# A change to a kernel

A Trainium2 kernel in raw Bass. Each change is traced through the code before it is run; then its result is given, and at the end why.

## The inputs

From the reference program:

~~~python
D_MODEL = 1024
BATCH = 1
SEQ = 256
DEPTH = 1
NSA_WIDTH = D_MODEL // 2
POOL_WIDTH = D_MODEL // 4
SGU_WIDTH = D_MODEL // 4
MIX_WIDTH = NSA_WIDTH + POOL_WIDTH + SGU_WIDTH
NSA_HEADS = 8
NSA_KV_GROUPS = 2
HEADS_PER_GROUP = NSA_HEADS // NSA_KV_GROUPS
HEAD_DIM = NSA_WIDTH // NSA_HEADS
KV_WIDTH = NSA_KV_GROUPS * HEAD_DIM
GATE_WIDTH = NSA_HEADS * 3
CMP_STRIDE = 16
CMP_LEN = 2 * CMP_STRIDE
CMP_HIDDEN = 2 * HEAD_DIM
SEL_BLOCK = 64
SEL_TOPK = 16
N_LOCAL_SEL = 2
SEL_RATIO = SEL_BLOCK // CMP_STRIDE
SEL_AGG = (1.0, 2.0, 2.0, 2.0, 1.0)
FORCE_SCORE = 1e9
WINDOW = 512
Q_BLOCK = 128
REL_BUCKETS = 32
REL_MAX_DIST = 1024
POOL_WINDOWS = (2, 4, 8, 16)
POOL_GROUPS = len(POOL_WINDOWS)
POOL_CH = POOL_WIDTH // POOL_GROUPS
SGU_GROUPS = 4
SGU_CH = SGU_WIDTH // SGU_GROUPS
SGU_CHUNK = 128
IN_WIDTHS = (NSA_WIDTH, KV_WIDTH, KV_WIDTH, KV_WIDTH, KV_WIDTH, KV_WIDTH, KV_WIDTH,
             GATE_WIDTH, POOL_WIDTH, SGU_WIDTH, SGU_WIDTH)
MEM_LEN = 256
def setup_inputs(seed=0):
    out = dict(first_inputs(seed))
    for name, value in second_inputs(seed + 1).items():
        if name != "x":
            out[name + "_2"] = value
    return out
def setup_inputs(seed=0):
    import zlib
    import numpy as np
    out = dict(_drawn_inputs(seed))
    spreads = {}
    factors = {'cmp_b1': 8.0,
     'cmp_b2': 8.0,
     'sgu_norm_b': 8.0,
     'conv_b': 6.794,
     'norm_mix_2': 5.807,
     'gdn_norm_2': 8.0,
     'dsa_q_norm_2': 8.0,
     'dsa_k_norm_2': 8.0,
     'conv_dw_b_2': 8.0,
     'conv_ln_g_2': 64.0,
     'conv_ln_b_2': 43.938,
     'norm_mem_2': 8.0,
     'norm_cross_2': 8.0,
     'xa_q_norm_2': 8.0,
     'xa_k_norm_2': 8.0,
     'norm_mlp_2': 15.185}
    for name, (base, spread) in spreads.items():
        noise = np.random.default_rng([zlib.crc32(name.encode()), seed]).standard_normal(out[name].shape)
        drawn = base * np.exp(spread * noise) if base else spread * noise
        out[name] = __import__('jax').numpy.asarray(drawn.astype(out[name].dtype))
    for name, factor in factors.items():
        out[name] = (out[name] * factor).astype(out[name].dtype)
    return out
~~~

## The kernel

This version passes the check below. Parts that the changes do not touch are left out, as marked.

~~~python
from contextlib import ExitStack
import numpy as np
import concourse.bass as bass
from concourse import mybir
F32 = mybir.dt.float32
F32R = mybir.dt.float32r
ALU = mybir.AluOpType
ACT = mybir.ActivationFunctionType
AX = mybir.AxisListType.X
P = 128
SEQ = 256
TT = SEQ // P
# ... lines 13 to 16 left out
HEADS = 8
GROUPS = 2
HG = HEADS // GROUPS
HEAD_ORDER = tuple(g * HG + i for i in range(HG) for g in range(GROUPS))
DK = 64
CMP_STRIDE = 16
CMP_LEN = 32
NCMP = SEQ // CMP_STRIDE - 1
# ... lines 25 to 51 left out
    at, out = 0, {}
# ... lines 53 to 56 left out
PAR, NPAR = columns([
    ("gains", 8 * KD), ("cmp_pos", 2 * CMP_PAIRS), ("cmp_b1", 2), ("cmp_w2", 128), ("cmp_b2k", 1),
    ("cmp_b2v", 128), ("relb", HEADS), ("pool_w", 128), ("pool_scale", 2), ("sgu_g", 256), ("sgu_b", 256),
# ... lines 60 to 72 left out
GAIN = {n: i for i, n in enumerate(["mix", "memkv", "mem", "ffn", "mix2", "mem2", "cross", "mlp"])}
def shape_constants():
# ... lines 75 to 79 left out
    row, col = i[:, None], i[None, :]
    same = row // CHUNK == col // CHUNK
# ... lines 82 to 96 left out
    for g, w in enumerate(POOL_WINDOWS):
# ... lines 98 to 123 left out
def plan():
    tiles = []
# ... lines 126 to 128 left out
    tiles.extend((n,) for n in ("q0", "q1", "bias_row", "kcvc", "kskw", "vsvw", "gates", "pool", "u", "v", "cmp_h", "cmp_kv"))
# ... lines 130 to 135 left out
    tiles.extend(("cmp_pT", t) for t in range(TT))
    tiles.extend(("pT", t, h) for h in range(HEADS) for t in range(TT))
# ... lines 138 to 145 left out
    tiles.extend((n,) for n in ("ug0", "ug1", "cq", "ck", "abw", "ab", "dq", "dqi", "dk"))
# ... lines 147 to 157 left out
    tiles.extend((n, t) for n in ("kA", "vA", "kk", "qk") for t in range(TT))
# ... lines 159 to 165 left out
    tiles.extend((n, t) for n in ("gu", "gw") for t in range(TT))
# ... lines 167 to 200 left out
def block_kernel(nc, a, out):
    ctx = ExitStack()
    with ctx:
# ... lines 204 to 225 left out
        accs = [ctx.enter_context(nc.psum_tensor(f"acc{b}", [P, 512], F32)) for b in range(4)]
        bias_rows_dram = nc.dram_tensor("bias_rows_scratch", [HEADS, DIST_COLS], F32, kind="Internal").ap()
# ... lines 228 to 231 left out
        def cut(at, *shape):
            n = int(np.prod(shape))
            assert at + n <= ARENA
            v = arena[:, at:at + n]
            if len(shape) == 1:
                return v
            names = "abcd"[:len(shape)]
            return v.rearrange(f"p ({' '.join(names)}) -> p {' '.join(names)}", **dict(zip(names, shape)))
# ... lines 240 to 250 left out
        tiles, units, fills = plan()
        TILE = {n: i for i, n in enumerate(tiles)}
        UNIT = {n: i for i, n in enumerate(units)}
        FILL = {n: i for i, n in enumerate(fills)}
        tile_full = sem("tile_full")
        tile_read = [sem(f"tile_read{b}") for b in range(NB)]
        acc_full = sem("acc_full")
# ... lines 258 to 264 left out
        def drained(name):
            return tile_read[TILE[name] % NB], TILE[name] // NB + 1
        def reader(name):
            return tile_read[TILE[name] % NB]
        def acc(name):
            return accs[FILL[name] % 4]
        def acc_filled(name):
            return acc_full, FILL[name] + 1
        def acc_drained(name):
            return acc_read, FILL[name] + 1
# ... lines 275 to 281 left out
        SPLIT = {u: i for i, u in enumerate(split_units)}
# ... lines 283 to 292 left out
        ACTS = {n: i for i, n in enumerate(act_parts)}
# ... lines 294 to 298 left out
        LOWS = {n: i for i, n in enumerate(n for n in act_parts if n not in low_drains)}
# ... lines 300 to 310 left out
            return slot_of(name).rearrange(
                f"p s ({' '.join(names)}) -> p s {' '.join(names)}", **dict(zip(names, shape)))
        def loaded(name):
            return unit_loaded[UNIT[name] % RING], 16 * (UNIT[name] // RING + 1)
        params_in = sem("params_in")
        consts_in = sem("consts_in")
        first_params_in = sem("first_params_in")
        first_consts_in = sem("first_consts_in")
        x_in = [sem(f"x_in{t}") for t in range(TT)]
        mem_in = sem("mem_in")
        hots_in = sem("hots_in")
        bias_rows_out = sem("bias_rows_out")
        bias_tile_in = sem("bias_tile_in")
        gain_in = sem("post_gain_in")
        shifted_in = sem("kv_shifted_in")
        squares = sem("squares_summed")
        rstd_ready = sem("rstd_ready")
        normed = sem("x_normed_ready")
        x_done = sem("x_updated")
        blocks_ready = sem("cmp_blocks_ready")
        scored = sem("scores_biased")
        neg_max = sem("neg_max_ready")
        exped = sem("exp_done")
        weighed = sem("probs_weighed")
        sgu_stat = sem("sgu_stats_ready")
        sgu_rstd = sem("sgu_rstd_ready")
        sgu_normed = sem("sgu_normed_ready")
        masked_ws = sem("sgu_weights_masked")
        pooled = sem("pool_diff_ready")
        cmp_biases = sem("cmp_bias_ready")
        dve_chain = sem("dve_chain")
        act_chain = sem("act_chain")
        pool_chain = sem("pool_chain")
        gated = sem("ffn_gated")
        gate_act = sem("ffn_gate_act")
        tap2 = sem("ffn_tap2")
        out_done = sem("out_done")
        heads_done = sem("heads_attended")
        across_sq = sem("across_squares_ready")
        across_done = sem("across_normed")
        row_squares = sem("row_squares_ready")
        row_roots = {tag: sem(f"row_roots_{tag}") for tag in ("l", "xk", "o")}
        scaled_o = sem("gdn_o_scaled")
        level_masked = sem("level_masked")
        first_invT = sem("first_invT_ready")
        xq_squares = sem("xq_squares_ready")
        mem2_in = sem("mem2_in")
        tap3 = sem("gdn_last_tap")
        silu_done = sem("gdn_silu_done")
        idx_sum = sem("index_scores_summed")
        idx_causal = sem("index_scores_causal")
        picked = sem("topk_picked")
        dmask_ready = sem("dsa_mask_ready")
        d_max = sem("dsa_neg_max")
        d_exp = sem("dsa_exp_done")
        d_weighed = sem("dsa_probs_weighed")
        softplus_ln = sem("softplus_ln_ready")
        decay_sum = sem("decay_summed")
        decay_exp = sem("decay_exps_ready")
        rows_ready = sem("gate_rows_ready")
        gamma_diff = sem("gamma_exponents")
        gamma_exp = sem("gamma_exp_done")
        gamma_ready = sem("gammas_masked")
        kb_ready = sem("kb_ready")
        qe_ready = sem("qe_ready")
        v_news = sem("v_new_ready")
        conv_out = sem("conv31_done")
        conv_out_low = sem("conv31_first_half_done")
        conv_sq_ready = sem("ln_squares_ready")
        conv_norm = sem("ln_normed")
        conv_mix = sem("conv_mix_ready")
        x_max = sem("cross_neg_max")
        x_weighed = sem("cross_probs_weighed")
        relu_sq = sem("mlp_squared")
        relu_high = sem("mlp_square_high")
        mix_tail = sem("mix_tail_ready")
        qT = cut(0, 4, SEQ)
        toeplitz = cut(1024, HEADS, SEQ)
# ... lines 389 to 395 stand in the diff
        cmp_kT = cut(6656, NCMP)
        cmp_v = cut(6672, P)
        gates = cut(6800, TT, HEADS, 3)
        cmp_bias = cut(6848, TT, HEADS, NCMP)
        cmp_p = cut(7088, TT, HEADS, 32)
        cmp_pT = cut(7600, GROUPS, SEQ)
        soft = cut(8112, TT, 3, HEADS, 4)
        bias_rows = cut(8304, 384)
        probs = [[cut(8704 + (2048 if t else 0) + h * (512 if t else 256), 2, P * (t + 1)) for h in range(HEADS)]
                 for t in range(TT)]
        uT = cut(14848, 2, SEQ)
        v_n = cut(15360, TT, SEQ)
        v_g = cut(15872, TT, SEQ)
        kmT = cut(16384, KD, SEQ)
        vm = cut(18432, TT, D)
        hots = cut(16384, DIST_COLS)
        pool_a = cut(17408, 2, 272)
        pool_b = cut(17952, 2, 272)
        pool_c = cut(18496, 2, 272)
        pool_s = cut(19040, 2, SEQ)
        pool_d = cut(19552, 2, SEQ)
        qmT = cut(0, KD, SEQ)
        mprobs = [cut(2048 + 1024 * t, MEM_HEADS, SEQ) for t in range(TT)]
        mprobsT = cut(24576, MEM_HEADS, TT, SEQ)
        msoft = small[:, 0:TT * 3 * MEM_HEADS].rearrange("p (t k h) -> p t k h", t=TT, k=3)
        conv = [cut(512 * i, 2, SEQ) for i in range(3)]
        act_g = [cut(1536 + 256 * i, SEQ) for i in range(2)]
        prod = [cut(2048 + 256 * i, SEQ) for i in range(2)]
        prod_s = [cut_split(16384 + 512 * i, 2, SEQ) for i in range(4)]
        at_rest = cut_split(4096, 2, KD, SEQ)
        act_s = {"mix": (cut_split(12800, KD, SEQ), cut_split(24576, KD, SEQ)),
                 "memkv": (cut_split(24576, KD, SEQ), cut_split(3072, KD, SEQ)),
                 "mix2": (cut_split(24576, KD, SEQ), cut_split(7168, KD, SEQ))}
        act_s.update({stage: (at_rest[:, 0], at_rest[:, 1]) for stage in
                      ("out", "mem", "wo", "ffn", "out2", "cross", "xwo", "mlp")})
        slot_of_unit, held_before, in_slot = {}, {}, {}
        phases = ((SPLIT_INPUTS, (None, 20480, 8704)), (("mk", "mv"), (None, 20480)),
                  (("out", "mq", "wo", "up", "down"), (None, 20480, 12288, 8192)),
                  (SPLIT_INPUTS_2 + ("qkv", "z"), (None, 20480)),
                  (("out2", "xq", "xwo", "m1", "m2"), (None, 12352, 20480, 8192)))
        for kinds, slots in phases:
            phase_units = [u for u in split_units if (u if isinstance(u, str) else u[0]) in kinds]
            for i, u in enumerate(phase_units):
                at = slots[i % len(slots)]
                slot_of_unit[u] = extra_slot.rearrange("p (s n) -> p s n", s=2) if at is None else cut_split(at, 2, 2048)
                overlapping = [v for v, where in in_slot.items() if where == at or None not in (where, at)
                               and abs(where - at) < 4096]
                held_before[u] = max(overlapping, key=split_units.index) if overlapping else None
                in_slot[u] = at
        def slot_of(name):
            return slot_of_unit[name]
        cqT = cut(0, 2, SEQ)
        ckvT = cut(512, SEQ)
        kidxT = cut(768, SEQ)
        dqT = cut(1024, 2, SEQ)
        dqiT = cut(1536, 2, SEQ)
        dkT = cut(2048, SEQ)
        dv = cut(19576, TT, DK)
        dsq = cut(2432, 2, SEQ)
        dsk = cut(2944, SEQ)
        w_idx = cut(3968, TT, 4)
        ab_cols = small[:, 0:TT * 8].rearrange("p (t n) -> p t n", t=TT)
        top8 = cut(3976, TT, 8)
        dsoft = cut(19704, TT, 2, DSA_HEADS)
        idx_score = [cut(4096 + 256 * t, P * (t + 1)) for t in range(TT)]
        dmask = [cut(4608 + 256 * t, P * (t + 1)) for t in range(TT)]
        relu_l = [[cut(5120 + 1024 * t + 512 * par, 2, P * (t + 1)) for par in range(2)] for t in range(TT)]
        dprobs = [cut(at, DSA_HEADS, P * (t + 1)) for t, at in enumerate((19720, 25600))]
        dprobsT = [cut(4096, 2, TT, SEQ), cut(20480, 2, TT, SEQ)]
        gate_s = cut(10240, 2, SEQ)
        y_pad = cut(10752, 2, CONV_TAPS - 1 + SEQ)
        conv_y = cut(11328, 2, SEQ)
        conv_sq = cut(11840, 2, SEQ)
        conv_term = [cut(9216 + SEQ * i, SEQ) for i in range(2)]
        qkv = cut(12352, 12, SEQ)
        zT = cut(16448, GDN_HEADS, SEQ)
        gate_rows = cut(15424, 4, SEQ)
        row_tmp = cut(17472, 2, SEQ)
# ... lines 474 to 499 left out
        ACROSS = {n: i for i, n in enumerate(chunk2)}
# ... lines 501 to 504 left out
        STATI = {n: i for i, n in enumerate(STATS)}
# ... lines 506 to 508 left out
        hT_free = {"mix": None, "memkv": full(("v",)), "mem": acc_filled(("mv", 3)), "ffn": full(("mq", 3))}
        hT_free.update({"mix2": full(("up", FFN_PAIRS - 1)), "mem2": full(("z", 1)), "cross": acc_filled(("xv", 1)),
# ... lines 511 to 522 left out
        for u in units:
# ... lines 524 to 526 left out
            if last_unit[product] == u:
                LAST_OF_UNIT[u] = acc_filled((product, 1 if product == "xv" else 3))
# ... lines 529 to 602 left out
        def _(pool):
# ... lines 604 to 623 left out
            pool.dma_start(bias_rows_dram[:, 0:384], bias_rows[0:HEADS, :]).then_inc(bias_rows_out, 16)
            pool.wait_ge(bias_rows_out, 16)
            pool.dma_start(toeplitz, bass.AP(tensor=bias_rows_dram.tensor, offset=bias_rows_dram.offset,
                                             ap=[[1, P], [DIST_COLS, HEADS], [1, SEQ]])).then_inc(bias_tile_in, 16)
# ... lines 628 to 636 left out
            for g, w in enumerate(POOL_WINDOWS):
                dst = spare[g]
                link(pool.tensor_tensor(dst[:, :, 16:272], src[:, :, 16:272], src[:, :, 16 - w // 2:272 - w // 2], ALU.add))
                half = slice(64 * (g % 2), 64 * (g % 2) + 64)
# ... lines 641 to 695 left out
            for level in range(LEVELS):
                if level == 1:
                    pool.wait_ge(*full(("do",)))
                elif level == 2:
# ... lines 700 to 708 left out
        def _(act):
# ... lines 710 to 714 left out
            def square(name, views):
                if STATI[name]:
                    act.wait_ge(squares, STATI[name])
                for j, v in enumerate(views):
# ... lines 719 to 749 left out
            for i in range(2):
                name = (f"q{i}",)
                drain(name, qT[:, 2 * i:2 * i + 2, :], halves(name), scale=DK ** -0.5).then_inc(reader(name), 1)
# ... lines 753 to 757 left out
            for g in range(GROUPS):
                src = kcvcT[DK * g:DK * g + DK]
                act.dma_start(pairs[0:DK, :, g, :], src).then_inc(shifted_in, 16)
                act.dma_start(pairs[DK:P, :, g, 0:SEQ - 1], src[:, :, 1:SEQ]).then_inc(shifted_in, 16)
# ... lines 762 to 764 left out
            drain(("vsvw",), values.rearrange("p j t d -> p t j d"),
# ... lines 766 to 783 left out
            for t in range(TT):
                for h in HEAD_ORDER:
                    n += 1
                    act.wait_ge(neg_max, n + t + 1)
                    if h == 0:
                        for hh in range(HEADS):
                            ins = act.activation(cmp_p[:, t, hh, 0:NCMP], cmp_p[:, t, hh, 0:NCMP], ACT.Exp,
# ... lines 791 to 801 left out
            for t in range(TT):
                for half in range(2):
                    f = ("mv", 2 * t + half)
                    act.wait_ge(*acc_filled(f))
                    act.activation(vm[:, t, 512 * half:512 * half + 512], acc(f)[:, :], ACT.Copy).then_inc(acc_read, 1)
# ... lines 807 to 811 left out
            for i in range(2):
                act.wait_ge(*acc_filled(("o", i)))
            act.wait_ge(mix_tail, 1)
            act.wait_ge(*drained(("pool_out",)))
            for c in MIX_ORDER:
                high_mix("out", c, mixT[:, 2 * c:2 * c + 2, :] if c >= 2 else
                         acc(("o", c))[:, :].rearrange("p (c t) -> p c t", c=2))
            high_parts(upto(("mq", 1)))
            def post_squares(product, stage):
                for t in range(TT):
                    act.wait_ge(*acc_filled((product, 2 * t + 1)))
                    square((stage, t), [acc((product, 2 * t + half))[:, :] for half in range(2)])
# ... lines 824 to 835 left out
            m = HEADS * TT + TT
# ... lines 837 to 1019 left out
            for t in range(TT):
                act.wait_ge(*acc_filled(("xv", t)))
                act.activation(xv[:, t, :], acc(("xv", t))[:, :], ACT.Copy).then_inc(acc_read, 1)
# ... lines 1023 to 1071 left out
        def _(dve):
# ... lines 1073 to 1083 left out
            def drain_norm(stage):
# ... lines 1085 to 1088 left out
                def low_rows(t, half):
                    high, low = act_s[stage]
                    at = slice(4 * half, 4 * half + 4), slice(P * t, P * t + P)
# ... lines 1092 to 1118 left out
            dve.tensor_copy(bias_rows[0:HEADS, :], bank(("bias_row",))[0:HEADS, 0:384]).then_inc(reader(("bias_row",)), 1)
# ... lines 1120 to 1122 left out
            for kv in range(2):
                for g in range(GROUPS):
                    v = pairs[:, kv, g, :].rearrange("p (c j e) -> p j c e", j=8, e=2)
                    for hi in range(2):
                        ins = dve.tensor_tensor(blocks[:, kv, 8 * hi:8 * hi + 8, g, :], v[:, :, hi:hi + NCMP, 0],
                                                pos[:, kv, 8 * hi:8 * hi + 8].unsqueeze(2).broadcast_to([P, 8, NCMP]), ALU.add)
# ... lines 1129 to 1141 left out
            name = ("cmp_kv",)
            dve.wait_ge(*full(name))
            dve.tensor_scalar(cmp_kT, bank(name)[:, 0:NCMP], parc("cmp_b2k"), None, ALU.add)
            for j in range(4):
                rows_j = slice(32 * j, 32 * j + NCMP)
                ins = dve.tensor_tensor(cmp_v[rows_j, :], bank(name)[rows_j, 64:64 + P], parc("cmp_b2v")[rows_j, :], ALU.add)
            ins.then_inc(reader(name), 1)
            scale_rows("memkv", lambda t: xn[:, t, :])
            dve.memset(cmp_bias[:, 0, :, :], MASKED).then_inc(cmp_biases, 1)
            dve.wait_ge(bias_tile_in, 16)
            dve.wait_ge(cmp_biases, 1)
            for t in range(TT):
                first = P * t + P - CMP_LEN
                n = first // CMP_STRIDE + 1
                dve.tensor_copy(cmp_bias[:, t, :, 0:n], toeplitz[:, :, 0:first + 1:CMP_STRIDE][:, :, ::-1]
                                ).then_inc(cmp_biases, 1)
            dve.wait_ge(cmp_biases, 3)
            for t in range(TT):
                if t == 0:
                    dve.memset(cmp_p.rearrange("p t h c -> p (t h c)"), 0.0).then_inc(scored, 1)
                    dve.wait_ge(scored, 1)
                for g in range(GROUPS):
                    name = ("cmp_s", t, g)
                    hs = slice(HG * g, HG * g + HG)
                    dve.wait_ge(*full(name))
                    dve.tensor_tensor(cmp_p[:, t, hs, 0:NCMP],
                                      bank(name)[:, 0:HG * NCMP].rearrange("p (h c) -> p h c", h=HG),
                                      cmp_bias[:, t, hs, :], ALU.add).then_inc(reader(name), 1)
                dve.wait_ge(*drained(name))
                link(dve.tensor_reduce(soft[:, t, 0, :, 0], cmp_p[:, t, :, 0:NCMP], AX, ALU.max))
                dve.tensor_scalar(soft[:, t, 0, :, 0], soft[:, t, 0, :, 0], MASKED / 2, -1.0, ALU.max, ALU.mult
                                  ).then_inc(neg_max, 1)
                for h in HEAD_ORDER:
                    name = ("s", t, h)
                    n = P * (t + 1)
                    dve.wait_ge(*full(name))
                    dve.tensor_tensor(probs[t][h], bank(name)[:, 0:2 * n].rearrange("p (j s) -> p j s", j=2),
                                      toeplitz[:, h, 0:n][:, ::-1].unsqueeze(1).broadcast_to([P, 2, n]), ALU.add
                                      ).then_inc(reader(name), 1)
                    dve.wait_ge(*drained(name))
                    dve.tensor_reduce(soft[:, t, 0, h, 1:3], probs[t][h], AX, ALU.max, negate=True).then_inc(neg_max, 1)
                low_parts(upto(("mk", 0)) + t)
            name = ("pool_out",)
            dve.wait_ge(*full(name))
            dve.tensor_tensor(mixT[:, 4:6, :], bank(name)[:, :].rearrange("p (c t) -> p c t", c=2),
                              parc("pool_scale").unsqueeze(2).broadcast_to([P, 2, SEQ]), ALU.mult).then_inc(reader(name), 1)
            name = ("sgu_out",)
            dve.wait_ge(*full(name))
            for c in range(2):
                ins = dve.tensor_tensor(mixT[:, 6 + c, :].rearrange("p (t i) -> p t i", t=TT),
                                        bank(name)[:, SEQ * c:SEQ * c + SEQ].rearrange("p (t i) -> p t i", t=TT),
                                        parc("sgu_bias")[:, P * c:P * c + P].unsqueeze(1).broadcast_to([P, TT, P]), ALU.add)
            ins.then_inc(reader(name), 1)
            dve.wait_ge(*drained(name))
            dve.wait_ge(*drained(("u",)))
            dve.tensor_tensor(mixT[:, 6:8, :], mixT[:, 6:8, :], uT, ALU.mult).then_inc(mix_tail, 1)
            drain_norm("memkv")
            low_parts(upto(("mk", 2)))
            for t in range(TT):
                dve.wait_ge(exped, (HEADS + 1) * (t + 1))
                den = soft[:, t, 1, :, 0:3]
                link(dve.tensor_scalar(den, den, 1.0, None, ALU.max))
                link(dve.reciprocal(den, den))
                link(dve.tensor_tensor(den, den, gates[:, t, :, :], ALU.mult))
                dve.tensor_tensor(cmp_p[:, t, :, 0:NCMP], cmp_p[:, t, :, 0:NCMP],
                                  den[:, :, 0:1].broadcast_to([P, HEADS, NCMP]), ALU.mult).then_inc(weighed, 1)
                for h in range(HEADS):
                    dve.tensor_tensor(probs[t][h], probs[t][h],
                                      den[:, h, 1:3].unsqueeze(2).broadcast_to([P, 2, P * (t + 1)]), ALU.mult
                                      ).then_inc(weighed, 1)
                    if h % 4 == 3:
                        low_parts(upto(("mk", 3)) + 2 * t + h // 4)
            low_parts(upto(("mv", 3)))
            for t in range(TT):
                name = ("cmp_pT", t)
                dve.wait_ge(*full(name))
                dve.tensor_copy(cmp_pT[:, :, P * t:P * t + P], bank(name)[:, 0:SEQ].rearrange("p (g t) -> p g t", g=GROUPS)
                                ).then_inc(reader(name), 1)
# ... lines 1220 to 1233 stand in the diff
                dve.wait_ge(gain_in, 16 * n_gain)
                for t in range(TT):
                    dve.wait_ge(rstd_ready, STATI[(stage, t)] + 1)
                    for half in range(2):
                        c = slice(512 * half, 512 * half + 512)
                        dve.scalar_tensor_tensor(out=xn[:, t, c], in0=acc((product, 2 * t + half))[:, :],
                                                 scalar=stat((stage, t)), in1=post_gain[:, c], op0=ALU.mult,
                                                 op1=ALU.mult).then_inc(acc_read, 1)
                    dve.wait_ge(*acc_drained((product, 2 * t + 1)))
                    dve.tensor_tensor(x[:, t, :], x[:, t, :], xn[:, t, :], ALU.add).then_inc(x_done, 1)
                    dve.wait_ge(x_done, 2 * (n_gain - 1) + t + 1)
            def low_mix(product, c, src):
                dve.wait_ge(*high_there(("mix", product, c)))
                high, low = act_s[product]
                return dve.tensor_tensor(low[:, 2 * c:2 * c + 2, :], src, high[:, 2 * c:2 * c + 2, :], ALU.subtract)
            for c in MIX_ORDER:
                low_mix("out", c, mixT[:, 2 * c:2 * c + 2, :] if c >= 2 else
                        acc(("o", c))[:, :].rearrange("p (c t) -> p c t", c=2)
                        ).then_inc(acts_low if c >= 2 else acc_read, 1)
            low_parts(upto(("mq", 1)))
            post_norm("out", "out_post", 1)
            scale_rows("mem", lambda t: x[:, t, :], upto(("mq", 2)))
            drain_norm("mem")
            low_parts(upto(("wo", 0)))
            for t in range(TT):
                for hp in range(2):
                    dve.wait_ge(*full(("ms", t, hp)))
                    dve.tensor_reduce(msoft[:, t, 0, 2 * hp:2 * hp + 2],
                                      bank(("ms", t, hp))[:, :].rearrange("p (h s) -> p h s", h=2), AX, ALU.max,
                                      negate=True).then_inc(neg_max, 1)
            for t in range(TT):
                for hp in range(2):
                    dve.wait_ge(*drained(("ms", t, hp)))
                    den = msoft[:, t, 1, 2 * hp:2 * hp + 2]
                    link(dve.reciprocal(den, den))
                    dve.tensor_tensor(mprobs[t][:, 2 * hp:2 * hp + 2, :], mprobs[t][:, 2 * hp:2 * hp + 2, :],
                                      den.unsqueeze(2).broadcast_to([P, 2, SEQ]), ALU.mult).then_inc(weighed, 1)
            for t in range(TT):
                for hp in range(2):
                    name = ("mpT", t, hp)
                    dve.wait_ge(*full(name))
                    dve.tensor_copy(mprobsT[:, 2 * hp:2 * hp + 2, :, P * t:P * t + P],
                                    bank(name)[:, :].rearrange("p (h s t) -> p h s t", h=2, s=TT)
                                    ).then_inc(reader(name), 1)
            low_parts(upto(("wo", 2)))
            for c in range(4):
                low_mix("wo", c, bank(("mo", c))[:, :].rearrange("p (c t) -> p c t", c=2)).then_inc(reader(("mo", c)), 1)
            low_parts(upto(("up", 1)))
            post_norm("wo", "wo_post", 2)
            scale_rows("ffn", lambda t: x[:, t, :], upto(("up", 2)))
            drain_norm("ffn")
            cw = parc("conv_w").rearrange("p (j g w) -> p j g w", g=2, w=3)
            def taps(j):
                name = ("up", j)
                dve.wait_ge(tap2, j + 1)
                for s in (1, 2):
                    for g in range(2):
                        c = conv[j % 3][:, g, s:SEQ]
                        ins = dve.scalar_tensor_tensor(out=c, in0=bank(name)[:, SEQ * g:SEQ * g + SEQ - s],
                                                       scalar=cw[:, j, g, 2 - s:3 - s], in1=c, op0=ALU.mult, op1=ALU.add)
                    if s == 1:
                        link(ins)
                ins.then_inc(reader(name), 1)
            def gate_times_value(j):
                dve.wait_ge(gate_act, j + 1)
                if j >= 4:
                    dve.wait_ge(unit_spent, SPENT[("down", (j - 4) // 2)])
                dve.tensor_tensor(prod_s[j % 4][:, 0, :], act_g[j % 2], conv[j % 3][:, 1, :], ALU.mult)
                link(dve.tensor_tensor(prod[j % 2], act_g[j % 2], conv[j % 3][:, 1, :], ALU.mult))
                dve.tensor_tensor(prod_s[j % 4][:, 1, :], prod[j % 2], prod_s[j % 4][:, 0, :], ALU.subtract
                                  ).then_inc(gated, 1)
            for j in range(FFN_PAIRS + 1):
                if j < FFN_PAIRS:
                    low_parts(min(upto(("up", j)) + ffn_ahead(j), last_down))
                    taps(j)
                    low_parts(min(before(("up", j + 1)) + ffn_ahead(j + 1), last_down))
                if j >= 1:
                    gate_times_value(j - 1)
# ... lines 1312 to 1530 left out
            for n in range(NCHUNK):
                t, r = n // 2, slice(CHUNK * (n % 2), CHUNK * (n % 2) + CHUNK)
# ... lines 1533 to 1571 left out
            def add_product(product):
                for t in range(TT):
                    for half in range(2):
                        f = (product, 2 * t + half)
                        c = slice(512 * half, 512 * half + 512)
                        dve.wait_ge(*acc_filled(f))
                        dve.tensor_tensor(x[:, t, c], acc(f)[:, :], x[:, t, c], ALU.add).then_inc(acc_read, 1)
# ... lines 1579 to 1623 left out
        def _(pe):
# ... lines 1625 to 1661 left out
            def split_matmul(out, lhs, rhs, start, stop):
                for n, (p, q) in enumerate(((0, 0), (0, 1), (1, 0))):
# ... lines 1664 to 1684 left out
            def split_product_unit(unit, first, last, lhs):
                pe.wait_ge(low_ready, SPLIT[unit] + 1)
                w = split_weights(unit, 2, D)
                for kk in range(2):
                    for t in range(TT):
                        for half in range(2):
                            ins = split_matmul(acc((unit[0], 2 * t + half))[:, :], lambda p: lhs(p, kk, t),
                                               lambda p: w[:, p, kk, 512 * half:512 * half + 512], first and kk == 0,
                                               last and kk == 1)
                            if last and kk == 1:
                                ins.then_inc(acc_full, 1)
                if not last:
                    ins.then_inc(unit_spent, 1)
            def split_product(name, order):
                open_product(name)
                for n, c in enumerate(order):
# ... lines 1701 to 1705 left out
            def open_product(product):
                if FILL[(product, 0)]:
                    pe.wait_ge(acc_read, FILL[(product, 0)])
# ... lines 1709 to 1718 left out
            pe.matmul(ps[0:HEADS, 0:384], relb, hots[0:REL_BUCKETS + 1, P:DIST_COLS], start=True, stop=True).then_inc(tile_full, 1)
# ... lines 1720 to 1729 left out
            split_tall(("v",), "v", "mix")
            ps = open_tile(("cmp_h",))
            pe.wait_ge(blocks_ready, 1)
            for kv, u in enumerate(("cmp_w1k", "cmp_w1v")):
                pe.wait_ge(*loaded(u))
                w = weights(u, CMP_PAIRS, P)
                for j in range(CMP_PAIRS):
                    ins = pe.matmul(ps[:, 32 * kv:32 * kv + 30], w[:, j, :],
                                    blocks[:, kv, j, :, :].rearrange("p g c -> p (g c)"),
                                    start=(j == 0), stop=(j == CMP_PAIRS - 1))
            ins.then_inc(tile_full, 1)
            ps = open_tile(("cmp_kv",))
            pe.wait_ge(*drained(("cmp_h",)))
            w2 = parc("cmp_w2").rearrange("p (v d) -> p v d", v=2)
            for g in range(GROUPS):
                pe.matmul(ps[DK * g:DK * g + DK, 0:NCMP], w2[:, 0, :], cmp_hT[:, 0, NCMP * g:NCMP * g + NCMP],
                          start=True, stop=True)
            for j in range(4):
                for g in range(GROUPS):
                    ins = pe.matmul(ps[32 * j:32 * j + NCMP, 64 + DK * g:64 + DK * g + DK],
                                    cmp_hT[:, 1, NCMP * g:NCMP * g + NCMP], w2[:, 1, :], start=True, stop=True)
            ins.then_inc(tile_full, 1)
            def head_rows(h):
                return slice(DK * (h // HG), DK * (h // HG) + DK)
            for u in ("q0", "q1", "kskw", "vsvw", "cmp_kv"):
                pe.wait_ge(*drained((u,)))
            for t in range(TT):
                for g in range(GROUPS):
                    ps = open_tile(("cmp_s", t, g))
                    for i in range(HG):
                        ins = pe.matmul(ps[:, NCMP * i:NCMP * i + NCMP], qT[head_rows(HG * g), i, P * t:P * t + P],
                                        cmp_kT[head_rows(HG * g), :], start=True, stop=True)
                    ins.then_inc(tile_full, 1)
                for h in HEAD_ORDER:
                    ps = open_tile(("s", t, h))
                    n = P * (t + 1)
                    pe.matmul(ps[:, 0:2 * n].rearrange("p (j s) -> p j s", j=2), qT[head_rows(h), h % HG, P * t:P * t + P],
                              keysT[head_rows(h), :, 0:n], start=True, stop=True).then_inc(tile_full, 1)
            ps = open_tile(("pool_out",))
            pe.wait_ge(pooled, 1)
            pw = parc("pool_w").rearrange("p (c d) -> p c d", c=2)
            for g in range(4):
                r = slice(64 * (g % 2), 64 * (g % 2) + 64)
                ins = pe.matmul(ps[r, SEQ * (g // 2):SEQ * (g // 2) + SEQ], pw[r, g // 2, :], pool_d[r, g // 2, :],
                                start=True, stop=True)
            ins.then_inc(tile_full, 1)
            ps = open_tile(("sgu_out",))
            pe.wait_ge(sgu_normed, TT)
            pe.wait_ge(masked_ws, 1)
            wsT = parc("sgu_wT").rearrange("p (h t) -> p h t", h=4)
            for h in range(4):
                for t in range(TT):
                    at = SEQ * (h // 2) + P * t
                    ins = pe.matmul(ps[64 * (h % 2):64 * (h % 2) + 64, at:at + P], v_n[:, t, 64 * h:64 * h + 64],
                                    wsT[:, h, :], start=True, stop=True)
            ins.then_inc(tile_full, 1)
            norm_T("memkv", 2)
            drained_norm("memkv")
            pair_of_chunks(("mk", 0), ("mk", 0))
            rows_split("memkv")
            for c in range(1, 4):
                split_pair(("mk", c), "memkv")
            open_product("mv")
            for i in range(4):
                split_product_unit(("mv", i), i == 0, i == 3,
                                   lambda p, kk, t: act_s["memkv"][p][:, 2 * i + kk, P * t:P * t + P])
            for t in range(TT):
                pe.wait_ge(weighed, 1 + t * (HEADS + 1))
                ps = open_tile(("cmp_pT", t))
                for g in range(GROUPS):
                    ins = pe.transpose(ps[:, P * g:P * g + P],
                                       cmp_p[:, t, HG * g:HG * g + HG, :].rearrange("p h c -> p (h c)"), ident)
                ins.then_inc(tile_full, 1)
            def probs_T(h):
                for t in range(TT):
                    pe.wait_ge(weighed, 1 + t * (HEADS + 1) + h + 1)
                    ps = open_tile(("pT", t, h))
                    for j in range(2):
                        for s in range(t + 1):
# ... lines 1809 to 1836 stand in the diff
            pair_of_chunks(("mq", 0), ("mq", 0))
            rows_split("mem")
            for c in range(1, 4):
                split_pair(("mq", c), "mem")
            for c in range(4):
                pe.wait_ge(*drained(("mk", c)))
                pe.wait_ge(*drained(("mq", c)))
            for t in range(TT):
                for hp in range(2):
                    ps = open_tile(("ms", t, hp))
                    for j in range(2):
                        h = 2 * hp + j
                        for dd in range(2):
                            ins = pe.matmul(ps[:, SEQ * j:SEQ * j + SEQ], qmT[:, 2 * h + dd, P * t:P * t + P],
                                            kmT[:, 2 * h + dd, :], start=(dd == 0), stop=(dd == 1))
                    ins.then_inc(tile_full, 1)
            for t in range(TT):
                for hp in range(2):
                    pe.wait_ge(weighed, TT * (HEADS + 1) + 2 * t + hp + 1)
                    ps = open_tile(("mpT", t, hp))
                    for j in range(2):
                        for s in range(TT):
                            at = P * (2 * j + s)
                            ins = pe.transpose(ps[:, at:at + P], mprobs[t][:, 2 * hp + j, P * s:P * s + P], ident)
                    ins.then_inc(tile_full, 1)
            pe.wait_ge(*acc_drained(("mv", 3)))
            for c in range(4):
                if c % 2 == 0:
                    for t in range(TT):
                        pe.wait_ge(*drained(("mpT", t, c // 2)))
                ps = open_tile(("mo", c))
                for dd in range(2):
                    for s in range(TT):
                        ins = pe.matmul(ps[:, SEQ * dd:SEQ * dd + SEQ], vm[:, s, SEQ * c + P * dd:SEQ * c + P * dd + P],
                                        mprobsT[:, c, s, :], start=(s == 0), stop=(s == TT - 1))
                ins.then_inc(tile_full, 1)
            split_product("wo", range(4))
            norm_T("ffn", 6)
            drained_norm("ffn")
            open_product("down")
            for j in range(FFN_PAIRS + DOWN_LAG):
                if j == 0:
                    pair_of_chunks(("up", 0), ("up", 0))
                    rows_split("ffn")
                elif j < FFN_PAIRS:
                    split_pair(("up", j), "ffn")
                if j >= DOWN_LAG and j % 2 == 1:
                    i = (j - DOWN_LAG) // 2
                    pe.wait_ge(gated, 2 * i + 2)
                    split_product_unit(("down", i), i == 0, i == FFN_PAIRS // 2 - 1,
                                       lambda p, kk, t: prod_s[(2 * i + kk) % 4][:, p, P * t:P * t + P])
            def across_sum(tag):
                pe.wait_ge(across_sq, ACROSS[tag] + 1)
                ps = open_tile(("across", tag))
                sq = chunk2[tag][1]
                if tag == "dk":
                    ins = pe.matmul(ps[:, 0:SEQ], conc("block_ones"), sq, start=True, stop=True)
                else:
                    ones = conc("block_ones") if tag == "dq" else conc("ones")
                    ins = pe.matmul(ps[:, :], ones, sq.rearrange("p c t -> p (c t)"), start=True, stop=True)
                ins.then_inc(tile_full, 1)
            norm_T("mix2", 8)
            drained_norm("mix2")
            pair_of_chunks(("ug0",), "ug0")
            rows_split("mix2")
            split_pair(("ug1",), "mix2", "ug1")
            split_pair(("cq",), "mix2", "cq")
            split_pair(("ck",), "mix2", "ck")
            ps = open_tile(("abw",))
            pe.wait_ge(*loaded("ab"))
            for t in range(TT):
                ins = tall(ps[:, 12 * t:12 * t + 12], weights("ab", KD, 12), 0, 12, t)
            ins.then_inc(tile_full, 1)
            ps = open_tile(("ab",))
            pe.wait_ge(*drained(("abw",)))
            for n in range(2):
                for t in range(TT):
                    at = SEQ * n + P * t
                    ins = pe.transpose(ps[0:4, at:at + P], ab_cols[:, t, 4 * n:4 * n + 4], ident)
# ... lines 1916 to 1929 left out
            pe.matmul(ps[0:DK, 0:SEQ], w_kvb[:, 0:DK], ckvT, start=True, stop=True)
            pe.matmul(ps[DK:P, 0:SEQ], w_kvb[:, 0:DK], ckvT, start=True, stop=True)
            for t in range(TT):
                ins = pe.matmul(ps[:, SEQ + DK * t:SEQ + DK * t + DK], ckvT[:, P * t:P * t + P], w_kvb[:, DK:P],
# ... lines 1934 to 1938 left out
            for t in range(TT):
                for par in range(2):
# ... lines 1941 to 1943 left out
                    r = slice(DK * par, DK * par + DK)
# ... lines 1945 to 1980 left out
            for t in range(TT):
                for par in range(2):
                    ps = open_tile(("dl", t, par))
                    n = P * (t + 1)
                    r = slice(DK * par, DK * par + DK)
# ... lines 1986 to 2047 left out
            for j in range(2):
                for par in range(2):
                    o = ps[DK * par:DK * par + DK, SEQ * j:SEQ * j + SEQ]
# ... lines 2051 to 2055 left out
            pe.wait_ge(acc_read, FILL[("xv", 0)])
            value_steps = [(i, kk, t) for i in range(2) for kk in range(4) for t in range(TT)]
            def cross_values(n):
                for i, kk, t in value_steps[:n]:
                    if kk == 0 and t == 0:
                        pe.wait_ge(*loaded(("xv", i)))
                    ins = pe.matmul(acc(("xv", t))[:, :], hT[:, 4 * i + kk, P * t:P * t + P],
                                    weights(("xv", i), 4, 512)[:, kk, :], start=(i == 0 and kk == 0),
                                    stop=(i == 1 and kk == 3))
                    if i == 1 and kk == 3:
                        ins.then_inc(acc_full, 1)
                    elif kk == 3 and t == 1:
# ... lines 2068 to 2099 left out
            for n in range(NCHUNK):
                t, lo = n // 2, CHUNK * (n % 2)
                r = slice(lo, lo + CHUNK)
# ... lines 2103 to 2179 left out
            for j in range(MLP_UNITS + MLP_LAG):
# ... lines 2181 to 2183 left out
                elif j < MLP_UNITS:
# ... lines 2185 to 2202 left out
def small_parameters(i):
    def a(name):
        return np.asarray(i[name])
    both = {}
# ... lines 2207 to 2214 left out
    both["relb"] = np.concatenate([a("rel_bias"), np.full((1, HEADS), MASKED, np.float32)], 0)
# ... lines 2216 to 2240 left out
def kernel(**inputs):
# ... lines 2242 to 2245 left out
    q = w_in[:, :512].reshape(D, GROUPS, HG, DK).transpose(0, 2, 1, 3).reshape(D, 512)
    kv = w_in[:, 768:1280].reshape(D, 2, 2, GROUPS * DK).transpose(0, 2, 1, 3).reshape(D, 512)
# ... lines 2248 to 2250 left out
    arrays = {
        "x": i["x"][0], "mem": i["mem"][0], "params": small_parameters(i), "consts": shape_constants(),
        "hots": bucket_one_hots(), "w_in": np.concatenate([q, w_in[:, 512:768], kv, w_in[:, 1280:]], 1), "cmp_w1": i["cmp_w1"][0].reshape(2, CMP_LEN * DK, P),
# ... lines 2254 to 2269 left out
~~~

## The check

Each version is built for the chip and then run in the instruction-level simulator with its race detector on. The run must end, and the outputs must be finite and agree with the reference within bounds. A version can fail by a data race, a semaphore race, a deadlock, NaN or inf, wrong values, a read of memory that it has not written, or a refusal by the build. The simulator fills memory that was never written with NaN and refuses most reads of bytes that still belong to an earlier tile. The race detector takes semaphore waits and drains, with what follows from them, as order. Queue order serves between TensorE's matmuls and transposes, except in the row-tile case below; on another engine it does not order a compute instruction's write after an earlier compute instruction's read, whatever the distance. It also counts as data races, when nothing orders them, two engines on one PSUM bank and 32-partition quadrant, reads included; two matmuls from different row tiles of one tiling mode into one bank and quadrant; and two Pool instructions in which different Q7 cores both read or both write the same 16 partitions, the cores being counted from each operand's start partition. A wait on an engine's compute instruction covers its earlier compute instructions. Most reads of SBUF or PSUM bytes last written under another tensor's name are refused, padding included.

## Change 1, to the kernel above

~~~diff
--- before.py
+++ after.py
@@ -389,7 +389,7 @@
         pairs = cut(3072, 2, GROUPS, SEQ)
         blocks = cut(4096, 2, CMP_PAIRS, GROUPS, NCMP)
         kcvcT = cut(5056, 2, SEQ)
-        probsT = [cut(3072 + 1024 * i, 2, TT, SEQ) for i in range(2)]
+        probsT = [cut(1024 + 1024 * i, 2, TT, SEQ) for i in range(4)]
         keysT = cut(5568, 2, SEQ)
         values = cut(6080, 2, TT, P)
         cmp_hT = cut(6592, 2, 32)
@@ -1220,14 +1220,15 @@
             for h in range(HEADS):
                 if h in (2, 5):
                     low_parts(upto(("out", MIX_ORDER[int(h == 5)])))
-                if h >= 2:
-                    k = h - 2
-                    dve.wait_ge(*(acc_filled(("o", k // 4)) if k % 4 == 3 else (heads_done, k - k // 4 + 1)))
+                if h == 4:
+                    dve.wait_ge(heads_done, 1)
+                elif h == 6:
+                    dve.wait_ge(*acc_filled(("o", 0)))
                 for t in range(TT):
                     name = ("pT", t, h)
                     n = t + 1
                     dve.wait_ge(*full(name))
-                    dve.tensor_copy(probsT[h % 2][:, :, 0:n, P * t:P * t + P],
+                    dve.tensor_copy(probsT[h % 4][:, :, 0:n, P * t:P * t + P],
                                     bank(name)[:, 0:SEQ * n].rearrange("p (j s t) -> p j s t", j=2, s=n)
                                     ).then_inc(reader(name), 1)
             def post_norm(product, stage, n_gain):
@@ -1809,28 +1810,37 @@
                             at = P * (j * (t + 1) + s)
                             ins = pe.transpose(ps[:, at:at + P], probs[t][h][:, j, P * s:P * s + P], ident)
                     ins.then_inc(tile_full, 1)
-            def attend(h):
-                g, c = h // HG, h // 2
+            def attend(c):
                 f = ("o", c // 2)
-                if h % 4 == 0 and FILL[f] >= 4:
+                if c % 2 == 0 and FILL[f] >= 4:
                     pe.wait_ge(acc_read, FILL[f] - 3)
-                if h == 0:
+                if c == 0:
                     for t in range(TT):
                         pe.wait_ge(*drained(("cmp_pT", t)))
-                for t in range(TT):
-                    pe.wait_ge(*drained(("pT", t, h)))
-                o = acc(f)[DK * (h % 2):DK * (h % 2) + DK, SEQ * (c % 2):SEQ * (c % 2) + SEQ]
-                pT = probsT[h % 2]
+                pair = (2 * c, 2 * c + 1)
+                for h in pair:
+                    for t in range(TT):
+                        pe.wait_ge(*drained(("pT", t, h)))
+                g = pair[0] // HG
+                o = [acc(f)[DK * i:DK * i + DK, SEQ * (c % 2):SEQ * (c % 2) + SEQ] for i in range(2)]
+                vg = slice(DK * g, DK * g + DK)
                 for j in range(2):
-                    pe.matmul(o, values[:, j, 0, DK * g:DK * g + DK], pT[:, j, 0, :], start=(j == 0), stop=False)
-                    pe.matmul(o[:, P:SEQ], values[:, j, 1, DK * g:DK * g + DK], pT[:, j, 1, P:SEQ], start=False, stop=False)
-                r = slice(32 * (h % HG), 32 * (h % HG) + NCMP)
-                return pe.matmul(o, cmp_v[r, DK * g:DK * g + DK], cmp_pT[r, g, :], start=False, stop=True)
-            for h in range(HEADS + 1):
-                if h < HEADS:
-                    probs_T(h)
-                if h >= 1:
-                    attend(h - 1).then_inc(acc_full if (h - 1) % 4 == 3 else heads_done, 1)
+                    for i, h in enumerate(pair):
+                        pe.matmul(o[i], values[:, j, 0, vg], probsT[h % 4][:, j, 0, :], start=(j == 0), stop=False)
+                    for i, h in enumerate(pair):
+                        pe.matmul(o[i][:, P:SEQ], values[:, j, 1, vg], probsT[h % 4][:, j, 1, P:SEQ], start=False, stop=False)
+                if c % 2:
+                    pe.wait_ge(heads_done, c // 2 + 1)
+                for i, h in enumerate(pair):
+                    r = slice(32 * (h % HG), 32 * (h % HG) + NCMP)
+                    ins = pe.matmul(o[i], cmp_v[r, vg], cmp_pT[r, g, :], start=False, stop=True)
+                return ins
+            for c in range(HEADS // 2 + 1):
+                if c < HEADS // 2:
+                    probs_T(2 * c)
+                    probs_T(2 * c + 1)
+                if c >= 1:
+                    attend(c - 1).then_inc(acc_full if (c - 1) % 2 == 1 else heads_done, 1)
             split_product("out", MIX_ORDER)
             norm_T("mem", 4)
             drained_norm("mem")
~~~

### Trace

1. Hunks in order.
 - Hunk 1: `probsT` grows from two buffers at 3072 and 4096 to four at 1024, 2048, 3072 and 4096, each 2*2*256 = 1024 columns.
 - Hunk 2 (VectorE): the wait for every `h >= 2` becomes one on `heads_done` at h = 4 and one on `acc_filled(("o", 0))` at h = 6. The copy goes to `probsT[h % 4]`.
 - Hunk 3 (TensorE): `attend` takes a pair of heads, interleaves their matmuls in one acc bank and adds `pe.wait_ge(heads_done, c // 2 + 1)` for odd c. The driver issues two `probs_T` per trip, and `acc_full`/`heads_done` get one increment per pair.

2. Space. The four buffers span 1024..5120. Buffers 2 and 3 occupy exactly the old range 3072..5120, which holds `pairs`, `blocks`, the first 64 columns of `kcvcT` and the "memkv" low part, `cut_split(3072, KD, SEQ)`. Buffers 0 and 1 are new there: 1024..3072 is exactly `toeplitz`, `cut(1024, HEADS, SEQ)`, 2048 columns. `qT` ends at 1024, so it is not touched.

3. Is `toeplitz` still read when the copy for h = 0 writes 1024? Its printed readers are on VectorE: the `cmp_bias` copies and the add `toeplitz[:, h, 0:n][:, ::-1]`. Queue order does not serve for a write after a read there. Each add carries `.then_inc(reader(name), 1)` and is followed by `dve.wait_ge(*drained(name))`, so the last one, for t = 1, is waited for before the loop ends. The `cmp_bias` copies are covered by `dve.wait_ge(cmp_biases, 3)`. The Pool DMA that fills the table was awaited through `bias_tile_in`. The table is dead and ordered by the time the first copy is issued.

4. Buffers 2 and 3 and the memkv low part: the mk and mv matmuls read 3072..5120. The copy for h = 2 waits `full(("pT", 0, 2))`, a transpose that TensorE issues after all mv units. The Trainium skill's TensorE page says matmuls start and complete in program order, so that wait covers the mv reads. `blocks` was consumed by cmp_h, earlier still; `kcvcT` was consumed by the DMA into `pairs`, before the blocks that cmp_h uses.

5. Later tenants of 1024..3072. `qmT` (0..2048) is filled after the mq matmuls and `mprobs[0]` (2048..3072) after the ms matmuls. Both come later in the TensorE queue than every `attend`, and their writers need those tiles full. `at_rest` starts at 4096; the ScalarE high parts for "out" come after `act.wait_ge(*acc_filled(("o", i)))` for both i, and `low_mix` waits on `high_there`. These reads of `probsT`, `values`, `cmp_v` and `cmp_pT` are therefore finished.

6. Reuse of the buffers, by hand.
 - h = 0..3: four different buffers, no wait needed.
 - h = 4, buffer 0: `dve.wait_ge(heads_done, 1)`. The first increment is on the last matmul of attend(0), which reads buffers 0 and 1. h = 5, buffer 1, is covered by the same wait.
 - h = 6, buffer 2: `acc_filled(("o", 0))`, incremented by the last matmul of attend(1), which reads buffers 2 and 3. h = 7 is covered.

7. Can the new order lock up? TensorE issues T0, T1; T2, T3, attend(0); T4, T5, attend(1); T6, T7, attend(2); attend(3). T2 and T3 need tiles drained by the copies of earlier heads, which wait on no attend. attend(0) needs the copies of h = 0 and 1, which are free. T4 and T5 need at most earlier copies through h = 3 if the ring has four banks; the value of NB is in a line left out, and a larger ring only loosens this. The copy of h = 4 needs attend(0), already issued before T4. attend(1) needs the copies of h = 2 and 3. The copy of h = 6 needs attend(1), ahead of T6. attend(2) needs h = 4 and 5; attend(3) needs h = 6 and 7. There is no cycle. The `low_parts` calls at h = 2 and 5 keep their place; their body is left out, but the printed ScalarE code waits for o only later.

8. Semaphore counts. `heads_done` is raised by attend(0) and attend(2), to 1 and 2. TensorE waits 1 at c = 1 and 2 at c = 3, each met by an earlier instruction of its own queue. `acc_full` rises at c = 1 and c = 3, two increments as before, so later `acc_filled` numbers hold. All printed waits on `heads_done` are in the changed code, and one engine raises it in order.

9. PSUM bits. Does one head's `start` clear another's sums? The PSUM page says a first matmul clears the bank over the quadrants written. Head 2c writes partitions 0..63 and head 2c+1 writes 64..127, so the two open groups lie in different quadrants. Heads 0 and 2 share quadrants, but attend(0) issues its last accumulation before attend(1) starts. For j = 0 the full 256 columns start, then columns 128..255 accumulate; j = 1 and the cmp matmul add. The sum is unchanged.

10. Row tiles. The values matmuls use all 128 rows. The cmp matmuls have 15 rows starting at 32*(h % 4). In attend(0), head 0 is at row 0 into quadrants 0 and 1, head 1 at row 32 into quadrants 2 and 3, so they never share a quadrant. In attend(1), head 2 at row 64 goes to head 0's bank and quadrants, and head 3 at row 96 to head 1's. Formerly the copies for h = 2 and 3 waited on `heads_done`, which ordered these; those waits are gone, and the copies of h = 2 and 3 are ungated now. The replacement is `pe.wait_ge(heads_done, c // 2 + 1)`, set directly before the cmp matmuls: at c = 1 value 1 means attend(0)'s last matmul, and thereby head 0's, is complete. For c = 3 value 2 does the same for heads 4 and 5. attend(2) writes the other bank.

11. The values matmuls of attend(1) precede that wait and follow attend(0)'s cmp matmuls in the same quadrants. They are of a different tiling mode (128 rows against 32), so the row-tile rule does not apply and TensorE queue order serves.

12. Operands. Both heads of a pair have the same `g = pair[0] // HG`: (0,1) and (2,3) give 0, the others 1. `cmp_v[r, vg]` and `cmp_pT[r, g, :]` start on the same partition. The reads `[:, j, 0, :]` and `[:, j, 1, P:SEQ]` are exactly what the copies for t = 0 (s = 0) and t = 1 (s = 0, 1) write; s = 1, columns 0..127, is never read. No NaN or stale toeplitz value enters. The `acc_read` wait at c % 2 == 0 equals the old one at h % 4 == 0.

13. Weighing. No fault was found. The riskiest new accesses are the copies onto `toeplitz`, closed by `dve.wait_ge(*drained(name))` in the score loop, and the cmp matmuls of the odd pairs, closed by `pe.wait_ge(heads_done, c // 2 + 1)`. What remains is an unseen user of 1024..3072 or of `heads_done`. The forecast is a pass.

Verdict before the run: it passes the check (chance of passing: 91 in 100).

### Result

The version passed the check. It also gave the right result on a Trainium2 chip.

## Why change 1 passed

A near version failed with a data race:

~~~text
PsumBankConflict: PSUM bank conflict (core 0): PE WRITE(acc0) and the earlier PE WRITE(acc0) both use PSUM bank 4, partitions 0-31, and nothing orders them: the earlier instruction is PE instruction #780 and engine PE is only synchronized with PE instructions through #771. PSUM collision: two Tensor Engine matmuls from different row tiles (stationary operands at SBUF partitions 0 and 64, tiling mode 32x64) write the same PSUM bank quadrant (partitions 0-63 and 0-63) without ordering. The PE array runs different row tiles of one tiling mode concurrently; on trn2 this is NRT error 1004 (PSUM_COLLISION) at 4 or more fp32 columns per matmul and silently wrong sums at 1-2 columns.
[cut]
~~~

From that version to this one:

~~~diff
--- before.py
+++ after.py
@@ -1830,4 +1830,6 @@
                     for i, h in enumerate(pair):
                         pe.matmul(o[i][:, P:SEQ], values[:, j, 1, vg], probsT[h % 4][:, j, 1, P:SEQ], start=False, stop=False)
+                if c % 2:
+                    pe.wait_ge(heads_done, c // 2 + 1)
                 for i, h in enumerate(pair):
                     r = slice(32 * (h % HG), 32 * (h % HG) + NCMP)
~~~

The weak point is the closing compressed-branch matmul, `pe.matmul(o[i], cmp_v[r, vg], cmp_pT[r, g, :], ...)`. Its row tile starts at `32 * (h % HG)`. Heads 0 and 2 therefore use rows 0 and 64, yet both write partitions 0 to 63 of the bank of `("o", 0)`. Heads 1 and 3 do the same at rows 32 and 96 on partitions 64 to 127.

The PSUM page says different row tiles may not access one bank at once and that software must order them; the message applies this to row tiles of one tiling mode. Queue order is not enough here.

In the kernel before the change, the copy for h = 2 waited for `heads_done` 1, and `attend(2)` waited for that copy. With four `probsT` buffers the copies of h = 2 and 3 wait for no attend, so that chain is gone. `pe.wait_ge(heads_done, c // 2 + 1)` replaces it. At c = 1 it waits for the first pair's last matmul, and at c = 3 for the third pair's.

The near version lacks only this wait. Its message names stationary partitions 0 and 64, mode 32x64, acc0, partitions 0-63, which is likely head 0 against head 2.

The table under buffers 0 and 1 is dead by then: each score add that reads `toeplitz` is followed by `dve.wait_ge(*drained(name))`.

The trace in hindsight. The forecast was right. Step 10 decided it: it found the lost ordering through the copies of h = 2 and 3, recounted rows 0, 32, 64 and 96, and named the new wait, with value 1 at c = 1 and 2 at c = 3. The near run confirms that the wait is needed. The pass settles for the checker step 11's mixed-mode claim and step 13's unseen users of 1024..3072; the chip also gave the right result. Step 7 rested on the left-out value of NB, and it and step 5 on code partly left out.

To carry over. When extra buffering removes a wait, check whether that wait also ordered small matmuls from different row tiles into one PSUM bank and quadrant, and look for the line that orders them now.
